# A change to a kernel

A Trainium2 kernel in raw Bass. Each change is traced through the code before it is run; then its result is given, and at the end why.

## The inputs

From the reference program:

~~~python
D_MODEL = 1024
BATCH = 1
SEQ = 1024
DEPTH = 1
CHUNK = 64
D_MIX = D_MODEL
RET_WIDTH = D_MIX // 2
RET_HEADS = 4
RET_DK = RET_WIDTH // RET_HEADS
RET_DV = RET_WIDTH // RET_HEADS
ROPE_BASE = 10000.0
GLA_WIDTH = D_MIX - RET_WIDTH
GLA_HEADS = 4
GLA_KEY_WIDTH = GLA_WIDTH // 2
GLA_DK = GLA_KEY_WIDTH // GLA_HEADS
GLA_DV = GLA_WIDTH // GLA_HEADS
GLA_GATE_RANK = 16
GLA_GATE_TAU = 16.0
D_FF = 4 * D_MODEL
LN_EPS = 1e-5
DEEPNORM_ALPHA = (2.0 * DEPTH) ** 0.25
DEEPNORM_BETA = (8.0 * DEPTH) ** -0.25
IN_SPLITS = (RET_WIDTH, RET_WIDTH, RET_WIDTH, RET_WIDTH,
             GLA_KEY_WIDTH, GLA_KEY_WIDTH, GLA_WIDTH, GLA_WIDTH, GLA_GATE_RANK)
D_IN_PROJ = sum(IN_SPLITS)
VALUE_SLOTS = (2, 6)
_first_inputs = first_inputs
_narrow_inputs = first_inputs
MEM_LEN = 256
D_MIX_2 = D_MODEL
SSD_WIDTH = D_MIX_2 // 2
SSD_HEAD_DIM = 64
SSD_HEADS = SSD_WIDTH // SSD_HEAD_DIM
SSD_GROUPS = 2
SSD_HEADS_PER_GROUP = SSD_HEADS // SSD_GROUPS
SSD_STATE = 128
SSD_CONV = 4
def setup_inputs(seed=0):
    out = dict(first_inputs(seed))
    for name, value in second_inputs(seed + 1).items():
        if name != "x":
            out[name + "_2"] = value
    return out
def setup_inputs(seed=0):
    import zlib
    import numpy as np
    out = dict(_drawn_inputs(seed))
    spreads = {}
    factors = {}
    for name, (base, spread) in spreads.items():
        noise = np.random.default_rng([zlib.crc32(name.encode()), seed]).standard_normal(out[name].shape)
        drawn = base * np.exp(spread * noise) if base else spread * noise
        out[name] = jnp.asarray(drawn.astype(out[name].dtype))
    for name, factor in factors.items():
        out[name] = (out[name] * factor).astype(out[name].dtype)
    return out
~~~

## The kernel

This version passes the check below. Parts that the changes do not touch are left out, as marked.

~~~python
from contextlib import ExitStack
import numpy as np
import concourse.bass as bass
from concourse import mybir
P = 128
SEQ = 1024
D = 1024
TT = SEQ // P
KT = D // P
HALF = 512
CHUNK = 64
EPS = 1e-5
# ... lines 13 to 17 left out
O_SCALE = 8.0
# ... lines 19 to 21 left out
F16 = mybir.dt.float16
# ... lines 23 to 45 left out
MIX2.update(dt=[(1536, 8)], s5rg=[(1544, 512)], rgg=[(2056, 256)])
def chunk_places(chunks):
    places, at = {}, 0
# ... lines 49 to 87 left out
def program(nc, I, out, block_decay):
    ctx = ExitStack()
    with ctx:
# ... lines 91 to 94 left out
        R = sb("R", [P, TT, D])
        XT = sb("XT", [P, 2, KT, SEQ], F16)
        Hf = sb("Hf", [P, 8192])
        H = Hf[:, :].bitcast(F16).rearrange("p (l k n) -> p l k n", l=2, k=KT)
        WS = sb("WS", [P, 2, 2048])
        WB = sb("WB", [P, 2, 2, 4096], F16)
        S = sb("S", [P, 15, 1024])
# ... lines 102 to 107 left out
        SM = sb("SM", [P, 88])
        PS = ctx.enter_context(nc.psum_tensor("PS", [P, 8, 512], F32))
        IDENT, LE, GT, ONES = (BASE[:, i, :] for i in range(4))
        TMP = S[:, 13:15, :].rearrange("p a n -> p (a n)").rearrange("p (q n) -> p q n", n=HALF)
# ... lines 112 to 123 left out
        corner_sum, corner_hi, corner_sums = sem("corner_sum"), sem("corner_hi"), sem("corner_sums")
        job_done = sem("job_done")
        side_done = sem("side_done")
        evac = [sem(f"evac{b}") for b in range(8)]
        tmp_full = sem("tmp_full")
        piece_done = sem("piece_done")
# ... lines 130 to 144 left out
        par_in = {n: sem(f"par_{n}") for n in ("ret", "gla", "ln1", "ln2", "rg", "s5", "iota", "ln1_2", "ln2_2", "ln3_2")}
# ... lines 146 to 155 left out
        NF = 4096 // HALF
        FAST = {"mlp1": range(2, NF), "mlp2": range(2, NF)}
# ... lines 158 to 180 left out
        def up_chunk(m, u):
            return C[m] + (2 * u - 1 if u else 0)
# ... lines 183 to 197 left out
        def form_at(m, u, form, l):
            i, a = FORM_INDEX[form], fast_slot(m, u)
            slot, i = (a, i) if i < 4 else (1 - a, i - 4)
            return WB[:, slot, l, i * 1024:(i + 1) * 1024].rearrange("p (k n) -> p k n", k=4)
        PRODUCTS = (("q21", "a12", 0), ("q11", "a11", 2), ("t1", "s1", 0), ("t2", "s2", 2), ("q22", "s4", 0),
                    ("t3", "s3", 2), ("t4", "a22", 2))
# ... lines 204 to 218 stand in the diff
        RU["mask"] = lambda h: S[:, 11, h * P:(h + 1) * P]
        RU["qdec"] = lambda h: S[:, 11, (4 + h) * P:(5 + h) * P]
        GU = {n: unit(S, i) for n, i in dict(q=0, k=1, b=2, bm=3, glr=8, kn=10).items()}
        GU.update({n: unit(R, i) for n, i in dict(eb=0, ebl=1, p1=2, p2=3, e1=4, e2=5).items()})
        GU.update(v=unit(S, 4, 2), gg=unit(R, 6, 2), on=unit(R, 4, 2), gw=S[:, 11, 512:768],
                  masks=S[:, 11, 0:512].rearrange("p (a n) -> p a n", a=4),
                  a=unit(S, 0, 4).rearrange("p (h t f n) -> p h t f n", h=2, t=TT, f=2),
                  st=unit(S, 6, 2).rearrange("p (c n) -> p c n", n=P))
# ... lines 227 to 289 left out
        VE = [Hf[:, 2048:3072], Hf[:, 6144:7168]]
# ... lines 291 to 352 left out
        res_ready = sem("res_ready")
# ... lines 354 to 393 left out
        def _(sp):
# ... lines 395 to 413 left out
            def wide_chunk(c, pieces):
                width = sum(n for _, _, n in pieces)
                for hf in range(2):
                    dst = WS[:, hf, 0:4 * width].rearrange("p (k n) -> p k n", k=4)
# ... lines 418 to 473 left out
        loaded_at = []
# ... lines 475 to 477 left out
        def _(pool):
# ... lines 479 to 489 left out
            def split_down(m, u, gated=False):
                c, slot = down_chunk(m, u), down_slot(m, u)
                if gated:
                    gate_rows(c)
                for hf in range(2):
                    pool.wait_ge(w_hi, hi_count(c) + 1 + hf)
                    n = slice(hf * 2048, (hf + 1) * 2048)
                    pool.tensor_tensor(WB[:, slot, 1, n], WS[:, hf, :], WB[:, slot, 0, n],
                                       ALU.subtract).then_inc(w_stage_free, 1)
# ... lines 499 to 509 left out
            def gate_columns(c, n):
                need_wide(pool, LATE_JOBS[n])
                row = S[:, 9, n * HALF:(n + 1) * HALF].rearrange("p (a n) -> p a n", a=1).to_broadcast([P, 4, HALF])
                for hf in range(2):
                    pool.wait_ge(w_loaded[hf], loaded_at[c])
# ... lines 515 to 517 left out
            def gate_rows(c):
                for hf in range(2):
                    row = S[:, 12, hf * HALF:(hf + 1) * HALF].rearrange("p (a n) -> p a n", a=1).to_broadcast(
                        [P, 4, HALF])
                    pool.wait_ge(w_loaded[hf], loaded_at[c])
# ... lines 523 to 525 left out
            def split_narrow(c, width):
                n = 4 * width
                for hf in range(2):
                    pool.wait_ge(w_hi, hi_count(c) + 1 + hf)
                    hi, lo = (rank_pair(hf, 0), rank_pair(hf, 1)) if c == C["glr"] else (
                        WB[:, c % 2, l, hf * n:(hf + 1) * n] for l in range(2))
                    pool.tensor_tensor(lo, WS[:, hf, 0:n], hi, ALU.subtract).then_inc(w_stage_free, 1)
# ... lines 533 to 544 left out
            def residual(tail, first, rows_at):
                pool.wait_ge(ln_rows, tail + 1)
                need_side_done(pool, SIDE[first] + 15)
                pool.wait_ge(piece_done, PIECES[first])
                for t in range(TT):
                    pool.tensor_tensor(R[:, t, :], R[:, t, :], S[:, rows_at, :], ALU.mult)
                    pool.drain()
                    pool.tensor_tensor(R[:, t, :], R[:, t, :], S[:, rows_at + 1, :], ALU.add)
                    pool.drain().then_inc(res_ready, 1)
            c = 0
            while c < N_CHUNKS:
                if c in (C["mlp1"], C["mlp2"]):
# ... lines 557 to 565 stand in the diff
                        if u in FAST[m]:
                            split_forms(m, u)
                        elif u > 1:
                            split(up_chunk(m, u) % 2, hi_count(up_chunk(m, u)) + 1)
                        split_down(m, u - 1, m == "mlp1")
                    split_down(m, NF - 1, m == "mlp1")
# ... lines 572 to 587 left out
            for t in range(TT - 1):
                pool.wait_ge(rows_ready, 8 * 6 + t + 1)
                pool.tensor_tensor(R[:, t, :], R[:, t, :], S[:, 1, :], ALU.add)
                pool.drain().then_inc(res_ready, 1)
        used_jobs = []
# ... lines 593 to 595 left out
        def _(pe):
# ... lines 597 to 622 left out
            def early_rows(c, A, t, ready=None):
                if t == 0:
                    pe.wait_ge(w_split, c + 1)
                    pe.wait_ge(piece_done, ready)
# ... lines 627 to 691 left out
            W = WB[:, C["glr"] % 2, 0, 0:256]
# ... lines 693 to 714 left out
            RU = ret_units
            def gate_job(pr, j):
                W = wide(C[f"gg{pr}"], 256)
# ... lines 718 to 724 left out
            for h in range(-1, 4):
                if h < 3:
                    pe.wait_ge(w_split, C[f"ret{h + 1}"] + 1)
                    W = wide(C[f"ret{h + 1}"])
# ... lines 729 to 799 left out
            GU = gla_units
# ... lines 801 to 803 left out
            for pr in range(2):
                pe.wait_ge(w_split, C[f"gla{pr}"] + 1)
                W = wide(C[f"gla{pr}"])
# ... lines 807 to 902 left out
            def out_projection(c0, A, src, ks=range(KT), started=False):
                for n, t in OUT_ORDER:
# ... lines 905 to 908 left out
                    W = wide(c0 + n)
# ... lines 910 to 1022 left out
            W = wide(C["z"])
# ... lines 1024 to 1044 left out
            def key_job(i):
# ... lines 1046 to 1050 left out
                W = wide(C[f"wk{n}"])
# ... lines 1052 to 1060 left out
            def value_job(i):
# ... lines 1062 to 1064 left out
                W = wide(C[f"wv{n}"])
# ... lines 1066 to 1072 left out
            for g in range(2):
                pe.wait_ge(w_split, C[f"ssd{g}"] + 1)
                W = wide(C[f"ssd{g}"])
# ... lines 1076 to 1141 left out
            W = wide(C["s5rg"])
# ... lines 1143 to 1156 left out
            W = wide(C["rgg"], 256)
# ... lines 1158 to 1193 left out
            for jj in range(8):
                tile = slice(jj * P, (jj + 1) * P)
                first, last = jj % 4 == 0, jj % 4 == 3
# ... lines 1197 to 1319 left out
        def _(act):
            J = [0]
            K = [0]
            Q = [0]
# ... lines 1324 to 1334 left out
            def to_tmp(src, func, scale=1.0, bias=0.0, extra=0):
                q = Q[0]
                Q[0] += 1
                if q >= 4:
                    act.wait_ge(piece_done, q - 3 + extra)
                return act.activation(TMP[:, q % 4, :], src, func, scale=scale, bias=bias)
# ... lines 1341 to 1349 left out
            def normalise(dst, t):
                NT[0] += 1
                act.wait_ge(norm_ready, NT[0])
                act.activation(dst, R[:, t, :], ACT.Identity, scale=SD[:, 2, t:t + 1],
                               bias=SM[:, 40 + t:41 + t]).then_inc(rows_ready, 1)
# ... lines 1355 to 1357 left out
            def round_half(slot, hf, n, loaded, used):
                if used is not None:
                    act.wait_ge(job_done, used)
                act.wait_ge(w_loaded[hf], loaded)
                act.activation(rank_pair(hf, 0) if n == 64 else WB[:, slot, 0, hf * n:(hf + 1) * n], WS[:, hf, 0:n],
                               ACT.Copy, scale=W_SCALE)
                act.activation(WS[:, hf, 0:n], WS[:, hf, 0:n], ACT.Copy, scale=W_SCALE).then_inc(w_hi, 1)
            def round_part(c, hf):
                round_half(c % 2, hf, 4 * narrow.get(c, HALF), loaded_at[c], used_jobs[c - 2] if c > 1 else None)
            def round_chunk(c):
                for hf in range(2):
                    if c in (C["out0"], C["out1"]):
                        act.wait_ge(w_gated, 2 * (c - C["out0"]) + hf + 1)
                    round_part(c, hf)
# ... lines 1372 to 1405 left out
            RU = ret_units
# ... lines 1407 to 1415 left out
            for h in range(-1, 4):
                nxt = h < 3
                if nxt:
                    if h >= 0:
                        act.wait_ge(mix_v, mv_ret(h, "rot"))
                    for j in range(4):
# ... lines 1422 to 1432 left out
                        dst, turned = (RU["qr"], RU["sw"]) if j < 2 else (RU["kr"], RU["swk"])
# ... lines 1434 to 1472 left out
            def queries_keys():
                for j in range(4):
                    b = wide_in()
                    dst = GU["q"] if j < 2 else GU["k"]
                    act.activation(dst[:, (j % 2) * HALF:(j % 2 + 1) * HALF], PS[:, b, :], ACT.Copy,
                                   scale=(0.125 if j < 2 else 1.0) * UNSCALE).then_inc(evac[b], 1)
            GU = gla_units
# ... lines 1480 to 1485 left out
            def load_x(hf):
                t = slice(4 * hf, 4 * hf + 4)
                act.dma_start(R[:, t, :], I["x"][0].rearrange("(t p) f -> p t f", p=P)[:, t, :]).then_inc(x_in[hf], 16)
            GU = gla_units
            v3 = GU["v"].rearrange("p (t n) -> p t n", t=TT)
            for pr in range(2):
# ... lines 1492 to 1496 left out
                for hf in range(2):
                    b = side_in()
                    z = GU["e1"][:, hf * HALF:(hf + 1) * HALF]
                    act.activation(z, PS[:, b, :], ACT.Identity, bias=col("gate_b", pr)).then_inc(evac[b], 1)
# ... lines 1501 to 1505 left out
                act.activation(GU["e2"], GU["e2"], ACT.Ln, bias=1.0).then_inc(mix_a, 1)
# ... lines 1507 to 1509 left out
                def values(j):
                    b = wide_in()
                    act.activation(v3[:, 2 * j:2 * j + 2, :], PS[:, b, :].rearrange("p (t n) -> p t n", t=2),
                                   ACT.Copy, scale=UNSCALE).then_inc(evac[b], 1)
# ... lines 1514 to 1526 left out
                for g in range(2):
                    b = side_in()
                    act.activation(GU["kn"][:, g * HALF:(g + 1) * HALF], PS[:, b, :],
                                   ACT.Copy).then_inc(evac[b], 1)
                round_chunk(C[("gla1", "out1")[pr]])
# ... lines 1532 to 1536 left out
                K[0] = k0 + 20
                for hh in range(2):
                    for hf in range(2):
# ... lines 1540 to 1553 stand in the diff
                    for _ in range(roots):
                        root_at(t)
                    normalise(S[:, 2 + t % 4, :] if roots == 2 else R[:, t, :], t)
# ... lines 1557 to 1564 stand in the diff
            load_x(1)
# ... lines 1566 to 1584 stand in the diff
                            setup(i)
                        act.wait_ge(job_done, j + 1)
                        q = Q[0]
# ... lines 1588 to 1600 stand in the diff
                    elif u == NF - 1 and u in fast:
                        act.wait_ge(up_done, 14 * (FAST_BASE[m] + u - 1))
                    else:
                        act.wait_ge(job_done, used_jobs[down_chunk(m, u) - 2])
                def round_down(u, hf):
                    c = down_chunk(m, u)
                    if m == "mlp1":
                        act.wait_ge(w_gated, 5 + 2 * u + hf)
                    down_free(u, hf)
                    round_half(down_slot(m, u), hf, 2048, loaded_at[c], None)
                def form_round(u, form):
                    return act.activation(form_at(m, u, form, 0), quad_stage(form), ACT.Copy)
                def up_forms(u):
                    c, at = up_chunk(m, u), FAST_BASE[m] + u - 2
                    if u == fast[0]:
                        act.wait_ge(job_done, used_jobs[up_chunk(m, u - 1)])
                    else:
                        act.wait_ge(up_done, 14 * at)
                    for hf, forms in enumerate((("q11",), ("q21", "q22"))):
                        act.wait_ge(w_loaded[hf], loaded_at[c])
                        for form in forms:
                            act.activation(form_at(m, u, form, 0), quad_stage(form), ACT.Copy, scale=W_SCALE)
                        act.drain()
# ... lines 1624 to 1632 stand in the diff
                    act.wait_ge(form_sum, 4 * at + 3)
                    form_round(u, "t3").then_inc(form_hi, 1)
                def last_form(u):
# ... lines 1636 to 1639 left out
                def fast_hidden(u):
                    at = FAST_BASE[m] + u - 2
                    def keep(i, job, f):
                        act.wait_ge(up_done, 14 * at + job + 1)
                        bank = 4 + (2 if job in (6, 7) else 0) + f
                        act.activation(kept(m, i, f), PS[:, bank, :], ACT.Copy).then_inc(up_kept, 1)
                    def squared(n):
# ... lines 1647 to 1651 left out
                        act.activation(TMP[:, q % 4, :], TMP[:, q % 4, :], ACT.Square).then_inc(tmp_full, 1)
# ... lines 1653 to 1666 left out
                    for f in range(2):
                        act.wait_ge(up_done, 14 * at + 13 + f)
                        q = Q[0]
                        to_tmp(PS[:, 6 + f, :], ACT.Relu, scale=UNSCALE * F_SCALE ** 0.5).then_inc(up_last, 1)
                        act.drain()
                        act.activation(TMP[:, q % 4, :], TMP[:, q % 4, :], ACT.Square).then_inc(tmp_full, 1)
# ... lines 1673 to 1693 left out
                def s5_setup(i):
                    if i == 1:
                        act.wait_ge(s5_free, 1)
                        s5_load(0)
                        act.activation(q(0), col("log_step", 0, 8), ACT.Exp).then_inc(s5_a, 1)
                    if i == 4:
                        act.wait_ge(s5_p, 1)
                        act.activation(q(3), q(1), ACT.Exp)
                        act.activation(q(4), q(1), ACT.Tanh, scale=0.5)
                        act.activation(q(6), q(2), ACT.Abs)
                        act.activation(q(5), q(2), ACT.Sin, scale=TWO_PI)
                        act.activation(q(7), q(2), ACT.Sin, scale=TWO_PI / 2)
                        act.drain()
                        act.activation(q(6), q(6), ACT.Sin, scale=-TWO_PI, bias=HALF_PI).then_inc(s5_a, 1)
                    if i == 7:
# ... lines 1709 to 1720 stand in the diff
                        last_form(u)
                        fast_hidden(u)
# ... lines 1723 to 1733 stand in the diff
                J[0] += 16
                if not last:
                    s5_turn(7)
                if last:
                    act.wait_ge(res_ready, 24)
                load_rows(name, lnw, lnb, 0 if last else 8)
                if last:
# ... lines 1741 to 1761 left out
            for q in range(4):
                b = side_in()
                to_tmp(PS[:, b, :], ACT.Copy, X_SCALE).then_inc(tmp_full, 1)
            act.activation(AROW, col("a_log", 0, 8), ACT.Exp)
            J[0] = ssd_wide(0, 0)
            for g in range(2):
                for f in range(4):
# ... lines 1769 to 1771 left out
                    for hf in range(2):
                        b = wide_in()
                        act.activation(RAW[n % 2][:, hf * HALF:(hf + 1) * HALF], PS[:, b, :],
                                       ACT.Copy, scale=UNSCALE).then_inc(evac[b], 1)
# ... lines 1776 to 1805 left out
                for t in range(TT):
# ... lines 1807 to 1811 left out
                    for i in {3 - g: [0], 4: [1], 6: [2], 7: [3]}.get(t, ()):
                        b = wide_in()
                        dst = (VE[i % 2][:, (i // 2) * HALF:(i // 2 + 1) * HALF] if g else
# ... lines 1815 to 1863 left out
            for i in range(2):
                for f in range(2):
                    for hf in range(2):
                        b = side_in()
                        act.activation(S[:, (2, 8)[i] + f, hf * HALF:(hf + 1) * HALF], PS[:, b, :], ACT.Sigmoid,
                                       bias=col(("rg_ba", "rg_bx")[i], f)).then_inc(evac[b], 1)
# ... lines 1870 to 1917 left out
            for f in range(2):
                for hf in range(2):
                    b = side_in()
                    act.activation(S[:, 10 + f, hf * HALF:(hf + 1) * HALF], PS[:, b, :], ACT.Sigmoid,
                                   bias=col("s5_glu_b", f)).then_inc(evac[b], 1)
# ... lines 1923 to 1938 left out
            for n in range(2):
                for hh in range(2):
                    h = 2 * n + hh
                    def head_turn(q):
                        K[0] = att_side(h, "t", q)
                        b = side_in()
                        act.activation(PTC[:, :, 2 * q * P:(2 * q + 2) * P],
                                       PS[:, b, :].rearrange("p (m n) -> p m n", m=2), ACT.Copy).then_inc(evac[b], 1)
                    for q in range(4):
# ... lines 1948 to 1967 left out
                        if h == 1 and q < 2:
                            round_part(C["wo0"], q)
                        if h == 3 and q % 2 == 0:
                            round_part(C["wo1"], q // 2)
                    head_turn(3)
                    for i in range(4):
                        K[0] = att_side(h, "o", i)
                        b = side_in()
                        to_tmp(PS[:, b, :], ACT.Copy, O_SCALE).then_inc(tmp_full, 1)
            K[0] = SIDE["wo"]
            J[0] = WIDE["wo"] + 16
# ... lines 1979 to 1985 stand in the diff
            J = [0]
            K = [0]
            Q = [0]
# ... lines 1989 to 1994 left out
            def side_in():
                k = K[0]
# ... lines 1997 to 2009 stand in the diff
            def inv_root(n, eps, at=None):
                c = slice(0, n) if at is None else slice(at, at + 1)
                var = SD[:, 0, c] if at is None else MV[:, at, 1:2]
# ... lines 2013 to 2032 left out
            for t in range(TT):
                dve.tensor_scalar(R[:, t, :], R[:, t, :], MV[:, t, 0:1], SD[:, 2, t:t + 1],
                                  ALU.subtract, ALU.mult).then_inc(rows_ready, 1)
# ... lines 2036 to 2044 left out
            def mod_evac(chunk):
                b = wide_in()
                dst, bias = mod_columns(chunk)
                return dve.scalar_tensor_tensor(dst, PS[:, b, 0:4], X_SCALE, bias, ALU.mult,
                                                ALU.add).then_inc(evac[b], 1)
            def mod_diagonal(chunk):
                b = wide_in()
                dst, bias = mod_columns(chunk)
# ... lines 2053 to 2057 left out
                return dve.scalar_tensor_tensor(dst, SM[:, 80:84], X_SCALE, bias, ALU.mult, ALU.add).then_inc(evac[b], 1)
# ... lines 2059 to 2087 left out
            def late_sum(i):
                for j in range(8):
# ... lines 2090 to 2092 left out
                    if j == 0:
                        dve.tensor_scalar(LATE_SUM, w, f, None, ALU.mult)
                    else:
# ... lines 2096 to 2106 stand in the diff
                for k in range(k0, k0 + 4):
                    b = 4 + K[0] % 4
                    K[0] += 1
                    split_piece(b, XT[:, 0, k, c], XT[:, 1, k, c])
# ... lines 2111 to 2139 left out
            RU = ret_units
# ... lines 2141 to 2155 left out
            for h in range(4):
# ... lines 2157 to 2168 left out
                for g in range(2):
                    K[0] = ret_side(h, "u", g)
                    b = side_in()
                    for u in range(4):
# ... lines 2173 to 2177 left out
                        if n == 0:
                            last = dve.tensor_copy(nxt, src)
                        else:
                            dve.drain()
                            last = dve.scalar_tensor_tensor(nxt, RU["rs"][:, n * P:(n + 1) * P], block_decay[h],
# ... lines 2183 to 2204 left out
            GU = gla_units
            dve.wait_ge(par_in["gla"], 48)
            chunks = lambda x: x.rearrange("p (c n) -> p c n", n=CHUNK)
            for pr in range(2):
# ... lines 2209 to 2235 left out
                for j in range(TT):
                    b = side_in()
                    dst = GU["a"][:, j % 2, 2 * (j // 2):2 * (j // 2) + 2, :, :]
# ... lines 2239 to 2241 left out
                for g in range(2):
                    banks = (side_in(), side_in())
                    for u in range(8):
# ... lines 2245 to 2249 left out
                        if c == 0:
                            last = dve.tensor_copy(GU["st"][:, 1, :], src)
                        else:
                            dve.drain()
                            last = dve.scalar_tensor_tensor(GU["st"][:, c + 1, :], GU["st"][:, c, :],
# ... lines 2255 to 2343 left out
            for t in range(TT):
# ... lines 2345 to 2348 left out
                for u in late_adds.get(t, ()):
                    dve.drain()
                    if u == 4:
# ... lines 2352 to 2359 stand in the diff
                def hidden(u, setup=None):
                    for j in range(8):
                        hf, f = j // 4, j % 4
                        bank = J[0] % 4
                        J[0] += 1
                        split_piece(bank, H[:, 0, 4 * (u % 2) + f, hf * HALF:(hf + 1) * HALF],
                                    H[:, 1, 4 * (u % 2) + f, hf * HALF:(hf + 1) * HALF])
                        if setup is not None:
                            setup(j)
                def split_hidden(u, n):
# ... lines 2370 to 2373 left out
                    dve.wait_ge(tmp_full, q + 1)
                    dve.tensor_copy(H[:, 0, k, c], TMP[:, q % 4, :])
                    dve.drain()
                    dve.tensor_tensor(H[:, 1, k, c], TMP[:, q % 4, :], H[:, 0, k, c], ALU.subtract).then_inc(piece_done, 1)
                def product_sum(u, n):
                    at, f = FAST_BASE[m] + u - 2, n % 2
                    bank, i, job, copy = ((4, 0, 2, 1), (4, 0, 8, 5), (6, 1, 10, 3))[n // 2]
                    if n < 2:
                        bank = 6
# ... lines 2383 to 2387 left out
                def form_sums(u, forms):
                    at = FAST_BASE[m] + u - 2
                    for form in forms:
# ... lines 2391 to 2394 left out
                        out, a, b = {"t1": ("q12", "q12", "q11"), "t2": ("q22", "q22", "t1"), "t3": ("q11", "t2", "q11"),
                                     "t4": ("q21", "q21", "t2")}[form]
# ... lines 2397 to 2449 stand in the diff
                        J[0] += 1
                        t, n = (j // 2, j % 2) if tail else (j % 8, j // 8)
# ... lines 2452 to 2454 left out
                        if between is not None:
                            between(j)
                        if tail and j % 2 == 1:
                            dve.drain()
                            (last_norm if last else lambda t: norm_rows(t, EPS))(t)
                            if j == 7 and not last:
                                columns_half(0, XT)
                for u in range(NF):
                    if u in fast:
# ... lines 2464 to 2467 left out
                        if not last and u in S5_IN_UP:
                            s5_round(S5_IN_UP[u])
                        for n in range(2, 6):
# ... lines 2471 to 2488 stand in the diff
                            if j == 9:
                                form_sums(u + 1, ("t2", "t3", "t4"))
                        if j == 6 and not last and u - 1 in S5_IN_DOWN:
                            s5_round(S5_IN_DOWN[u - 1])
                    down(u - 1, False, between)
                if not last:
                    dve.wait_ge(par_in[par], 32)
# ... lines 2496 to 2539 left out
            def s5_setup(j):
# ... lines 2541 to 2638 left out
            for g in range(2):
                for f in range(4):
# ... lines 2641 to 2647 left out
                    weight, bias = lambda k: col("conv_w", 8 * k + tile), col("conv_b", tile)
# ... lines 2649 to 2837 left out
            for part in range(2):
# ... lines 2839 to 2842 left out
                for y, hi, lo in parts:
                    dve.tensor_scalar(hi, y, M_SCALE, None, ALU.mult)
                dve.drain()
                for y, hi, lo in parts:
# ... lines 2847 to 2853 stand in the diff
                for t in range(4):
                    dve.drain()
                    gated_add(wide_job(at, 0, t), t, 0, None, False, scale)
                dve.wait_ge(par_in[par], 32)
                scale_rows().then_inc(ln_rows, 1)
                for t in range(TT):
                    dve.drain()
                    gated_add(wide_job(at, 1, t), t, 1, None, False, scale)
                    dve.drain()
                    norm_rows(t, EPS)
                    for u in late_adds.get(t, ()):
# ... lines 2865 to 2872 stand in the diff
            out_rows("ln1_2", M_SCALE)
            for h in range(4):
# ... lines 2875 to 2892 left out
                for i in range(4):
                    b = 4 + att_side(h, "o", i) % 4
                    d, hf = i // 2, i % 2
                    split_piece(b, H[:, 0, 2 * h + d, hf * HALF:(hf + 1) * HALF],
# ... lines 2897 to 2903 stand in the diff
        return np.asarray(a, np.float32).reshape(-1, P).T
    def spread(a):
# ... lines 2906 to 2926 left out
    for name, (at, n) in COLS.items():
# ... lines 2928 to 2966 left out
    I = {n: nc.dram_tensor(f"in_{n}", a.shape, F32, kind="ExternalInput").ap() for n, a in arrays.items()}
# ... lines 2968 to 2971 left out
~~~

## The check

Each version is built for the chip and then run in the instruction-level simulator with its race detector on. The run must end, and the outputs must be finite and agree with the reference within bounds. A version can fail by a data race, a semaphore race, a deadlock, NaN or inf, wrong values, a read of memory that it has not written, or a refusal by the build. The simulator fills memory that was never written with NaN and refuses most reads of bytes that still belong to an earlier tile.

## Change 1, to the kernel above

~~~diff
--- before.py
+++ after.py
@@ -204,15 +204,25 @@
         SIGN_UNITS = {"mlp1": {"s1": (2, 3), "s2": (4, 5), "s3": (6, 7), "s4": (8, 9)},
                       "mlp2": {"s1": (2, 3), "s2": (4, 5), "s3": (7, 8), "s4": (9, 10)}}
         KEPT_UNITS = {"mlp1": (10, 11), "mlp2": (11, 12)}
+        def unit(mem, i, n=1):
+            return mem[:, i:i + n, :].rearrange("p a n -> p (a n)")
+        KEPT_BLOCK = {"a11": "s3", "a12": "s4", "a21": "s1", "a22": "s2"}
+        def sum_tile(m, name, k):
+            return unit(S, SIGN_UNITS[m][name][0], 2)[:, k * HALF:(k + 1) * HALF]
         def sum_rows(m, name, l, k):
-            return S[:, SIGN_UNITS[m][name][l], :].bitcast(F16)[:, k * HALF:(k + 1) * HALF]
+            return sum_tile(m, name, k).bitcast(F16)[:, l * HALF:(l + 1) * HALF]
+        def block_tile(m, hf, k):
+            if m is None or (m == "mlp1" and hf == 1):
+                return None
+            return sum_tile(m, KEPT_BLOCK["a%d%d" % (hf + 1, k // 4 + 1)], k % 4)
         def block_rows(name, l, k):
             i, j = int(name[1]) - 1, int(name[2]) - 1
             return XT[:, l, 4 * j + k, i * HALF:(i + 1) * HALF]
+        CAST_SLOT = {"mlp1": 2, "mlp2": 1}
+        def sum_source(m, name):
+            return kept(m, *{"s1": (1, 1), "s3": (1, 0), "s2": (0, 0), "s4": (0, 1)}[name])
         def kept(m, i, f):
             return S[:, KEPT_UNITS[m][i], f * HALF:(f + 1) * HALF]
-        def unit(mem, i, n=1):
-            return mem[:, i:i + n, :].rearrange("p a n -> p (a n)")
         RU = {n: unit(S, i) for n, i in dict(qr=0, kr=1, qh=2, kh=3, sw=4, cos=5, sin=6, v=7, g0=10).items()}
         RU.update({n: unit(R, i) for n, i in dict(qd=0, kn=1, a=2, rs=3, on=4, g1=5).items()})
         RU["sw"], RU["swk"] = unit(S, 4), unit(R, 6)
@@ -557,9 +567,7 @@
                     m = "mlp1" if c == C["mlp1"] else "mlp2"
                     for u in range(2):
                         split((c + u) % 2, hi_count(c + u) + 1, 4)
-                    if m == "mlp2":
-                        residual(2, "wo", 0)
-                    else:
+                    if m == "mlp1":
                         need_wide(pool, LATE_JOBS[6])
                         need_wide(pool, LATE_JOBS[7])
                     for u in range(1, NF):
@@ -1540,14 +1548,20 @@
                         b = side_in()
                         to_tmp(PS[:, b, :], ACT.Copy, col("gla_norm", 2 * pr + hh)).then_inc(tmp_full, 1)
             barrier(3)
-            def columns_half(scale, bias):
+            def columns_half(scale, bias, m=None, hf=0):
                 for k in range(KT):
                     b = side_in()
-                    to_tmp(PS[:, b, :], ACT.Identity, scale(k), bias(k)).then_inc(tmp_full, 1)
+                    tile = block_tile(m, hf, k)
+                    if tile is None:
+                        to_tmp(PS[:, b, :], ACT.Identity, scale(k), bias(k)).then_inc(tmp_full, 1)
+                    else:
+                        Q[0] += 1
+                        act.activation(tile, PS[:, b, :], ACT.Identity, scale=scale(k), bias=bias(k)
+                                       ).then_inc(tmp_full, 1)
             def load_rows(name, w, bias, at=0):
                 act.dma_start(S[:, at, :], w.to_broadcast([P, D])).then_inc(par_in[name], 16)
                 act.dma_start(S[:, at + 1, :], bias.to_broadcast([P, D])).then_inc(par_in[name], 16)
-            def norm_tail(roots, scale, bias, first, early=False, second=True):
+            def norm_tail(roots, scale, bias, first, early=False, second=True, m=None):
                 if early:
                     round_chunk(first)
                 for t in range(TT):
@@ -1557,8 +1571,8 @@
                     if not early and t in (2, 3):
                         round_part(first, t - 2)
                     if t == 3:
-                        columns_half(scale, bias)
-                columns_half(scale, bias)
+                        columns_half(scale, bias, m, 0)
+                columns_half(scale, bias, m, 1)
                 if second:
                     round_chunk(first + 1)
             K[0] = SIDE["out"]
@@ -1566,19 +1580,23 @@
             load_rows("ln1", I["ln1_w"], I["ln1_b"])
             J[0] += 16
             norm_tail(2, lambda k: MODC[:, 3, k:k + 1], lambda k: MODC[:, 2, k:k + 1], C["mlp1"],
-                      second=False)
+                      second=False, m="mlp1")
             def mlp(m, name, lnw, lnb, last):
                 c0, fast = C[m], FAST[m]
                 s5_down, s5_up = ({}, {}) if last else (S5_IN_DOWN, S5_IN_UP)
-                def corner_cast(k, i):
-                    x, name = ((kept(m, 1, 1), "s1"), (kept(m, 1, 0), "s3"), (kept(m, 1, 1), "s2"),
-                               (kept(m, 0, 1), "s4"))[i]
-                    act.wait_ge(corner_sum, 16 * (m == "mlp2" and len(FAST["mlp1"]) > 0) + 4 * k + i + 1)
-                    act.activation(sum_rows(m, name, 0, k), x, ACT.Copy).then_inc(corner_hi, 1)
-                def hidden(setup=None, first=False, corners=None):
+                def corner_casts(slot):
+                    k = slot // 3
+                    if slot < 0 or slot % 3 != CAST_SLOT[m]:
+                        return
+                    for i, name in enumerate(("s1", "s3", "s2", "s4")):
+                        act.wait_ge(corner_sum, 16 * (m == "mlp2") + 4 * k + i + 1)
+                        act.activation(sum_rows(m, name, 0, k), sum_source(m, name), ACT.Copy).then_inc(corner_hi, 1)
+                def hidden(u, setup=None):
                     for i in range(8):
-                        if first and i == 4:
-                            round_chunk(c0 + 1)
+                        if u == 0 and i in (3, 5):
+                            round_part(c0 + 1, i // 4)
+                        if u == 1 and i in (1, 4):
+                            round_down(0, i // 4)
                         j = J[0]
                         J[0] += 1
                         if setup is not None:
@@ -1588,13 +1606,7 @@
                         to_tmp(PS[:, j % 4, :], ACT.Relu, scale=UNSCALE * F_SCALE ** 0.5)
                         act.drain()
                         act.activation(TMP[:, q % 4, :], TMP[:, q % 4, :], ACT.Square).then_inc(tmp_full, 1)
-                        if corners is not None and i >= corners:
-                            for n in ((), (0, 1), (2,), (3,))[i % 4]:
-                                corner_cast((i - corners) // 4 + (corners == 0), n)
-                def round_up(u):
-                    c = up_chunk(m, u)
-                    for hf in range(2):
-                        round_half(c % 2, hf, 2048, loaded_at[c], used_jobs[c - 2])
+                        corner_casts(8 * u + i - 4)
                 def down_free(u, hf):
                     if u + 1 in fast:
                         act.wait_ge(up_done, 14 * (FAST_BASE[m] + u - 1) + (4, 10)[hf])
@@ -1624,9 +1636,6 @@
                         act.activation(WS[:, hf, :], WS[:, hf, :], ACT.Copy, scale=W_SCALE).then_inc(form_hi, 1)
                     act.wait_ge(form_sum, 4 * at + 1)
                     form_round(u, "t1").then_inc(form_hi, 1)
-                    if u == fast[0]:
-                        corner_cast(3, 2)
-                        corner_cast(3, 3)
                     act.wait_ge(job_done, down_at[m, u - 2] + 8)
                     act.wait_ge(form_sum, 4 * at + 2)
                     form_round(u, "t2").then_inc(form_hi, 1)
@@ -1709,12 +1718,9 @@
                         act.wait_ge(s5_p, 2)
                         for k, n in enumerate((12, 9)):
                             act.dma_start(S5_LAMBDA[k].rearrange("(j p) -> p j", p=P), q(n), allow_slow_non_contiguous=True).then_inc(lambda_out, 16)
-                hidden(None if last else s5_setup, first=True, corners=4 if fast else None)
+                hidden(0, None if last else s5_setup)
                 for u in range(1, NF):
                     if u in fast:
-                        if u == fast[0]:
-                            corner_cast(3, 0)
-                            corner_cast(3, 1)
                         up_forms(u)
                         if u - 2 in s5_down:
                             s5_turn(s5_down[u - 2])
@@ -1723,11 +1729,7 @@
                         if u in s5_up:
                             s5_turn(s5_up[u])
                     else:
-                        if u > 1:
-                            round_up(u)
-                        for hf in range(2):
-                            round_down(u - 1, hf)
-                        hidden(corners=0 if fast and u == 1 else None)
+                        hidden(u)
                     J[0] += 16
                 for hf in range(2):
                     round_down(NF - 1, hf)
@@ -1979,7 +1981,7 @@
             act.wait_ge(res_ready, 16)
             load_rows("ln2_2", I["ln2_g_2"], I["ln2_b_2"])
             norm_tail(1, lambda k: col("ln2_g_2", k), lambda k: col("ln2_b_2", k), C["mlp2"],
-                      second=False)
+                      second=False, m="mlp2")
             mlp("mlp2", "ln3_2", I["ln3_g_2"], I["ln3_b_2"], True)
         @block.vector
         def _(dve):
@@ -1997,13 +1999,15 @@
                 K[0] += 1
                 dve.wait_ge(side_done, k + 1)
                 return 4 + k % 4
-            def split_piece(bank, hi, lo, extra=0):
+            def split_piece(bank, hi, lo, extra=0, tile=None):
                 q = Q[0]
                 Q[0] += 1
+                if tile is None:
+                    tile = TMP[:, q % 4, :]
                 dve.wait_ge(tmp_full, q + 1 + extra)
-                dve.tensor_copy(hi, TMP[:, q % 4, :]).then_inc(evac[bank], 1)
-                dve.drain()
-                dve.tensor_tensor(lo, TMP[:, q % 4, :], hi, ALU.subtract).then_inc(piece_done, 1)
+                dve.tensor_copy(hi, tile).then_inc(evac[bank], 1)
+                dve.drain()
+                dve.tensor_tensor(lo, tile, hi, ALU.subtract).then_inc(piece_done, 1)
             def barrier(n):
                 dve.drain().then_inc(phase_end, 1)
                 dve.wait_ge(phase_end, N_ENGINES * n)
@@ -2096,11 +2100,12 @@
                         dve.drain()
                         dve.scalar_tensor_tensor(LATE_SUM, w, f, LATE_SUM, ALU.mult, ALU.add)
                 dve.drain().then_inc(late_summed, 1)
-            def columns_half(hf, dst):
+            def columns_half(hf, dst, m=None):
                 for k in range(KT):
                     b = 4 + K[0] % 4
                     K[0] += 1
-                    split_piece(b, dst[:, 0, k, hf * HALF:(hf + 1) * HALF], dst[:, 1, k, hf * HALF:(hf + 1) * HALF])
+                    split_piece(b, dst[:, 0, k, hf * HALF:(hf + 1) * HALF], dst[:, 1, k, hf * HALF:(hf + 1) * HALF],
+                                tile=block_tile(m, hf, k))
             def quad(q):
                 k0, hf = QUADS[q]
                 c = slice(hf * HALF, (hf + 1) * HALF)
@@ -2352,8 +2357,8 @@
                         dve.wait_ge(x_in[1], 16)
                     gated_add(wide_job(at, 0, u), u, 0, 9, True, M_SCALE)
                 if t == 3:
-                    columns_half(0, XT)
-            columns_half(1, XT)
+                    columns_half(0, XT, "mlp1")
+            columns_half(1, XT, "mlp1")
             J[0] += 2 * TT
             def mlp(m, gate, par, last):
                 fast = FAST[m]
@@ -2397,53 +2402,43 @@
                         dve.drain()
                         dve.tensor_tensor(quad_stage(out), quad_stage(a), quad_stage(b),
                                           ALU.subtract).then_inc(form_sum, 1)
-                def corner_step(n):
-                    k, at = n // 12, 16 * (m == "mlp2" and len(FAST["mlp1"]) > 0) + 4 * (n // 12)
-                    a11, a12, x, y = kept(m, 0, 0), kept(m, 0, 1), kept(m, 1, 0), kept(m, 1, 1)
-                    def joined(dst, name):
+                def corner_joins(k):
+                    for name, dst in (("a21", kept(m, 1, 0)), ("a22", kept(m, 1, 1))):
                         dve.tensor_tensor(dst, block_rows(name, 0, k), block_rows(name, 1, k), ALU.add)
-                    def remainder(name, x, i):
-                        dve.wait_ge(corner_hi, at + i)
-                        dve.tensor_tensor(sum_rows(m, name, 1, k), x, sum_rows(m, name, 0, k), ALU.subtract)
-                    i = n % 12
-                    if i == 0:
+                def corner_sums_of(k, names):
+                    a11, a12 = sum_tile(m, "s3", k), sum_tile(m, "s4", k)
+                    a21, a22 = ((sum_tile(m, "s1", k), sum_tile(m, "s2", k)) if last else
+                                (kept(m, 1, 0), kept(m, 1, 1)))
+                    for name in names:
+                        x, y, op = {"s1": (a21, a22, ALU.add), "s3": (a11, a21, ALU.subtract),
+                                    "s2": (sum_source(m, "s1"), a11, ALU.subtract),
+                                    "s4": (a12, sum_source(m, "s2"), ALU.subtract)}[name]
                         dve.drain()
-                        joined(x, "a21")
-                    if i == 1:
-                        joined(y, "a22")
+                        dve.tensor_tensor(sum_source(m, name), x, y, op).then_inc(corner_sum, 1)
+                def corner_remainders(k):
+                    for i, name in enumerate(("s1", "s3", "s2", "s4")):
+                        dve.wait_ge(corner_hi, 16 * last + 4 * k + i + 1)
+                        dve.tensor_tensor(sum_rows(m, name, 1, k), sum_source(m, name), sum_rows(m, name, 0, k),
+                                          ALU.subtract)
+                    dve.drain().then_inc(corner_sums, 1)
+                def scale_residual(t):
+                    dve.tensor_tensor(R[:, t, :], R[:, t, :], S[:, 0, :], ALU.mult)
+                def corners(slot):
+                    k, i = slot // 3, slot % 3
+                    if slot < 0:
+                        return
+                    if i == 0 and last:
+                        corner_sums_of(k, ("s1", "s3", "s2", "s4"))
+                    if i == 1 and last:
+                        for t in range(2 * k, 2 * k + 2):
+                            scale_residual(t)
+                    if i == 0 and not last:
+                        corner_joins(k)
+                        corner_sums_of(k, ("s1",))
+                    if i == 1 and not last:
+                        corner_sums_of(k, ("s3", "s2", "s4"))
                     if i == 2:
-                        joined(a11, "a11")
-                    if i == 3:
-                        joined(a12, "a12")
-                    if i == 4:
-                        dve.drain()
-                        dve.tensor_tensor(y, x, y, ALU.add).then_inc(corner_sum, 1)
-                    if i == 5:
-                        dve.drain()
-                        dve.tensor_tensor(x, a11, x, ALU.subtract).then_inc(corner_sum, 1)
-                    if i == 6:
-                        remainder("s1", y, 1)
-                    if i == 7:
-                        remainder("s3", x, 2)
-                    if i == 8:
-                        dve.drain()
-                        dve.tensor_tensor(y, y, a11, ALU.subtract).then_inc(corner_sum, 1)
-                    if i == 9:
-                        dve.drain()
-                        dve.tensor_tensor(a12, a12, y, ALU.subtract).then_inc(corner_sum, 1)
-                    if i == 10:
-                        remainder("s2", y, 3)
-                    if i == 11:
-                        remainder("s4", a12, 4)
-                        dve.drain().then_inc(corner_sums, 1)
-                def first_corners(j):
-                    if not last:
-                        s5_setup(j)
-                    for n in range(3 * max(j - 4, 0), 3 * max(j - 3, 0)):
-                        corner_step(n)
-                def next_corners(j):
-                    for n in range(12 + 3 * j, 15 + 3 * j):
-                        corner_step(n)
+                        corner_remainders(k)
                 def down(u, tail, between=None):
                     for j in range(16):
                         jj = J[0]
@@ -2471,18 +2466,23 @@
                             product_sum(u, n)
                         for n in range(2, 6):
                             split_hidden(u, n)
-                    elif u < 2:
-                        hidden(u, (first_corners, next_corners)[u])
+                    else:
+                        def setup(j):
+                            if u == 0 and not last:
+                                s5_setup(j)
+                            corners(8 * u + j - 4)
+                        hidden(u, setup)
                     if u == 0:
                         continue
-                    if u == 1 and last:
-                        dve.wait_ge(res_ready, 24)
                     def between(j):
+                        if last and u == 2:
+                            r = R[:, j % 8, (j // 8) * HALF:(j // 8 + 1) * HALF]
+                            dve.drain()
+                            op = dve.tensor_tensor(r, r, S[:, 1, (j // 8) * HALF:(j // 8 + 1) * HALF], ALU.add)
+                            if j >= 8:
+                                op.then_inc(res_ready, 1)
                         if u in fast and j in (1, 2):
                             split_hidden(u, 5 + j)
-                        if fast and u == 1:
-                            for n in {0: (36, 37, 38), 1: (39, 40, 41), 4: (42, 43), 5: (44, 45), 8: (46, 47)}.get(j, ()):
-                                corner_step(n)
                         if u + 1 in fast:
                             if j == 3:
                                 form_sums(u + 1, ("t1",))
@@ -2847,7 +2847,7 @@
                     dve.scalar_tensor_tensor(lo, y, M_SCALE, hi, ALU.mult, ALU.subtract)
                 dve.drain().then_inc(s5_rows, 1)
             barrier(5)
-            def out_rows(par, scale):
+            def out_rows(par, scale, m=None):
                 if par == "ln2_2":
                     dve.wait_ge(res_ready, 16)
                 at = J[0]
@@ -2865,8 +2865,8 @@
                         dve.drain()
                         gated_add(wide_job(at, 0, u), u, 0, None, False, scale)
                     if t == 3:
-                        columns_half(0, XT)
-                columns_half(1, XT)
+                        columns_half(0, XT, m)
+                columns_half(1, XT, m)
                 J[0] += 2 * TT
             K[0] = SIDE["o2"]
             J[0] = WIDE["o2"]
@@ -2897,7 +2897,7 @@
                                 H[:, 1, 2 * h + d, hf * HALF:(hf + 1) * HALF])
             K[0] = SIDE["wo"]
             J[0] = WIDE["wo"]
-            out_rows("ln2_2", O_SCALE)
+            out_rows("ln2_2", O_SCALE, "mlp2")
             mlp("mlp2", None, "ln3_2", True)
 def packed(x):
     def columns(a):
~~~

### Trace

1. Hunks in order.
- Helpers: `sum_tile(m, name, k)` is a 512-column fp32 tile of two S rows. `sum_rows` now puts hi and lo inside that one tile. `block_tile` maps the column pieces of a11, a12 (and a21, a22 in mlp2) onto the tiles of s3, s4, s1, s2. `CAST_SLOT` and `sum_source` are new.
- Pool: `residual(2, "wo", 0)` is removed.
- ACT `columns_half` and `norm_tail`: pieces can go to S tiles instead of TMP.
- ACT `corner_casts`, `hidden(u, setup)`: new slots for casts and for rounding chunk c0+1 and down 0; semaphores `corner_sum`, `corner_hi`, `w_hi`.
- ACT `up_forms` and main loop: the old casts and `round_up` are removed.
- DVE `split_piece(tile=)`, `columns_half(m)`, `out_rows(m)`.
- DVE corner code: `corner_joins`, `corner_sums_of`, `corner_remainders`, `scale_residual`, `corners`; in `between`, the S row 1 add with `res_ready`.

2. Layout. For mlp1, s3 is rows 6,7, so `sum_tile("s3", 0)` is columns 0..511 of row 6, 2048 bytes. `sum_rows(..., 0, 0)` is the first 1024 bytes of it, `sum_rows(..., 1, 0)` the second. k=3 is columns 1536..2047, inside the two rows. `block_tile("mlp1", 0, 0)` gives name a11, thus the s3 tile 0; k=4 gives a12, the s4 tile 0. For mlp2, hf=1, k=0 gives a21, the s1 tile 0. Every index is in bounds.

3. Are TMP counts still right when a piece skips TMP? ACT does `Q[0] += 1` and `.then_inc(tmp_full, 1)`; DVE `split_piece` also counts Q, waits `tmp_full` at q+1 and increments `evac` and `piece_done`. A later `to_tmp` waits `piece_done` at q-3, which covers piece q-4, the last possible user of its slot. The counts close.

4. Do the early tile writes collide with norm data? In mlp1 `normalise` writes `S[:, 2 + t % 4, :]`, rows 2..5. `block_tile` returns None for mlp1 with hf 1, and hf 0 uses rows 6..9. The call `gated_add(..., 9, True, M_SCALE)` raises row 9, which tiles k=6,7 overwrite at t=3. Its body is left out. The pool already multiplies a row 9 gate into weights in `gate_columns`, but that does not show what the argument 9 does. This stays open.

5. Rounding order. In `hidden(0)` chunk c0+1 is rounded at i=3 (hf 0) and i=5 (hf 1). In `hidden(1)` down 0 is rounded at i=1 and i=4. The order of `w_hi` increments is the old one. `down_free(0, hf)` waits for the last job of the up chunk 0, since `down_chunk(m, 0) - 2` is that chunk by the old slot rule, and those jobs precede hidden 1. No cycle appears.

6. Removed residual. DVE scales R at slots 1, 4, 7, 10, the last at u=1, j=6, before `down(0)` adds anything. PE has finished reading R, because the column pieces were already split. At u=2 `between` adds S row 1 after a drain; 8 increments at j=8..15 take `res_ready` from 16 to 24, which ACT awaits before `load_rows` overwrites rows 0,1. DVE waited for 16 in `out_rows`, so the pool's increments cannot stand in. This closes.

7. Slot order for a deadlock. mlp1, k=0: DVE forms s1 at j=4 and s3, s2, s4 at j=5; ACT casts at i=6 after its own `tmp_full`; DVE awaits `corner_hi` at j=6, after piece 6. mlp2: sums at j=4, casts at i=5, remainders at j=6. A middle trip, k=2 in mlp1: DVE slots 6 and 7 (u=1, j=2,3), ACT slot 8 (i=4). Last, k=3: slots 9, 10, 11. Values end at `corner_sum` 16 for mlp1 and 32 for mlp2. No cycle.

8. Arithmetic in mlp1: kept(1,1) = a21 + a22; kept(1,0) = a11 - a21; kept(0,0) = s1 - a11; kept(0,1) = a12 - s2. These match the removed steps. The next `corner_joins` overwrites kept only after `corner_remainders` has awaited all four casts.

9. Who still reads the block tile when a cast overwrites it? DVE in mlp1, slot 1:
`corner_sums_of(k, ("s3", "s2", "s4"))`, with `a11` = `sum_tile(m, "s3", k)`. The s3 subtraction brings `corner_sum` to 4k+2. Then, after a drain, the s2 subtraction reads `a11` again: `"s2": (sum_source(m, "s1"), a11, ALU.subtract)`, reaching 4k+3.
ACT: `for i, name in enumerate(("s1", "s3", "s2", "s4"))`, with `act.wait_ge(corner_sum, ... + 4 * k + i + 1)`. For s3, i=1, the wait is 4k+2. The activation then writes `sum_rows(m, "s3", 0, k)`, the first 1024 bytes of the very tile a11. At k=0, ACT may write S row 6, bytes 0..1023, once `corner_sum` is 2, while the DVE read of row 6 for s2 completes only at 3.

10. Does another wait order them? ACT's `to_tmp` at slot 3k+2 waits `piece_done` at q-3, satisfied by the piece of slot 3k-2, two hidden slots before the sums of k even begin. `job_done` comes from PE, whose bank reuse depends on `evac` of four pieces back, also before these sums. The s1 cast needs only 4k+1. DVE's drain orders DVE alone; the Trainium skill's big-picture page says engines run in parallel and synchronize only through semaphores. Nothing orders the s2 read before the ACT write.

11. mlp2 has a second instance. a21 is `sum_tile(m, "s1", k)`; s1 reaches 16+4k+1, ACT then writes the s1 hi half into it, and DVE's s3 still reads a21 as `a11 - a21`. The s3/a11 pair repeats. The s2 and s4 casts are safe: a22 is read last by s1, and a12 by s4, both before the counts awaited. The former casts wrote rows apart from the sources, which lay in kept, so the old waits sufficed there; the shared tile removes that.

12. Forecast. The write of s3 hi over a11 beside the s2 read is unordered from k=0 of mlp1, before any mlp2 corner is reached. Its consequence could be wrong values, but the missing order exists on every schedule and a race detector should report it first. The row 9 question is weaker and unresolved. The expected result is a data race in S.

Verdict before the run: it fails with a data race (chance of passing: 5 in 100).

### Result

The version failed with a data race.

~~~text
RaceCondition: Single-core race (core 0)
READ(S) without proper synchronization with prior op WRITE(S) which is Activation instruction #317, but this READ is only synchronized with Activation instructions through #313.
Prior Instruction I-15546 : ACT Activation wait:S[corner_sum]>=2 out=[dt.float16@S_set+12288:[[30720, 128], [1, 512]]] in=[dt.float32@S_set+11264:[[15360, 128], [1, 512]], 0, 1, 0] func=ActivationFunctionType.Copy  update:S[corner_hi]++1
Current Instruction I-19168 : DVE TensorTensor out=[dt.float32@S_set+10240:[[15360, 128], [1, 512]]] in=[dt.float32@S_set+11776:[[15360, 128], [1, 512]], dt.float32@S_set+6144:[[15360, 128], [1, 512]]] op=AluOpType.subtract  update:S[corner_sum]++1
~~~

## Trying a fix

Steps 9 to 11 found this. S_set+12288 in float16 and S_set+6144 in float32 are both row 6: s3's hi half over a11 at k=0. ACT waits `corner_sum` 2, while the s2 subtraction supplies 3. Waiting for all four sums also covers the a21 pair in mlp2.

~~~diff
--- before.py
+++ after.py
@@ -1589,6 +1589,6 @@
                     if slot < 0 or slot % 3 != CAST_SLOT[m]:
                         return
-                    for i, name in enumerate(("s1", "s3", "s2", "s4")):
-                        act.wait_ge(corner_sum, 16 * (m == "mlp2") + 4 * k + i + 1)
+                    act.wait_ge(corner_sum, 16 * (m == "mlp2") + 4 * k + 4)
+                    for name in ("s1", "s3", "s2", "s4"):
                         act.activation(sum_rows(m, name, 0, k), sum_source(m, name), ACT.Copy).then_inc(corner_hi, 1)
                 def hidden(u, setup=None):
~~~

The four sums end in four distinct `sum_source` places and need no cast, so DVE reaches 4k+4 (plus 16 in mlp2) before it waits on `corner_hi`. In both halves they come one slot before ACT's casts, so no cycle arises and no semaphore total changes. All reads of a11, a12, a21 and a22 then precede every overwrite. What remains from step 4 is the early writing of rows 6 to 9 in mlp1, whose other users, row 9's among them, are partly left out. Chance of passing: 85 in 100.

The patched version passed the check.

The run confirms that the four-sum wait orders the casts after the readers of the shared tiles, in both MLPs; the patched version was not run on a chip. The patch cures the fault. It makes some casts wait for more than they need: counts 2, 3, 3, 4 (plus 4k, and 16 in mlp2) would serve the casts in turn. The try's "one slot before ACT's casts" misses s1 in mlp1, whose sum comes two slots before.

## Why change 1 failed

The deciding rule is the Trainium skill's ("The Big Picture"): engines synchronize only through semaphores, and unsynced access to the same memory is a real hazard. Before the change the sources lay in `kept`, apart from the rows that the casts wrote, so a wait for the cast's own sum was enough. A chip could subtract packed fp16 bits in place of a11; not run.

The trace in hindsight. Step 9 decided it. Step 10's search for another order holds, and so does step 11's second instance in mlp2: it stood in the failing version too, which stopped before reaching it, and the patched version's wait of 16 + 4k + 4 removes it. Step 4 left `gated_add` with argument 9 open; its body is left out, and the patched version keeps those lines and passes, which settles the doubt for the simulator only. Step 5 rested on the left-out `down_chunk`.

To carry over. When a change lets a result share bytes with one of its inputs, find the last reader of that input on each engine across all later operations, and check that a wait, direct or through other waits, orders a writer on another engine after that reader. A wait for the sum being copied need not do so.
